# A change to a kernel

A Trainium2 kernel in Tile. Each change is traced through the code before it is run; then its result is given, and at the end why.

## The inputs

From the reference program:

~~~python
D_MODEL = 1024
BATCH = 1
SEQ = 256
DEPTH = 1
DEC_BATCH = 1
DEC_SEQ = 256
PAST_LEN = 128
HEAD_DIM = 64
N_HEADS_A = 8
N_KV_A = 2
WIN_A = 128
DILATED_GROUPS = ((128, 1), (512, 4), (2048, 16))
HB_PER_GROUP = 4
N_HEADS_B = HB_PER_GROUP * len(DILATED_GROUPS)
N_HEADS_M = 4
HEAD_DIM_M = 128
N_MEM = 256
D_FF = 4 * D_MODEL
NUM_BUCKETS = 32
MAX_DIST = 1024
N_BIAS_HEADS = N_HEADS_A + N_HEADS_B
EPS = 1e-6
NEG = -1e30
W_A = N_HEADS_A * HEAD_DIM
W_KV_A = N_KV_A * HEAD_DIM
W_B = N_HEADS_B * HEAD_DIM
W_B_OUT = HB_PER_GROUP * HEAD_DIM
W_M = N_HEADS_M * HEAD_DIM_M
IN_SPLITS = (W_A, W_KV_A, W_KV_A, W_B, W_B, W_B, W_M, D_MODEL, D_MODEL, D_MODEL)
N_IN = sum(IN_SPLITS)
kernel_name = "hybrid_gated_local_dilated_memory_encoder"
_drawn_inputs = setup_inputs
def setup_inputs(seed: int = 0) -> dict:
    key = jax.random.key(seed)
    ks = jax.random.split(key, 20)
    f32 = jnp.float32
    def dense(k, shape):
        return jax.random.normal(k, shape, f32) * (shape[-2] ** -0.5)
    def gain(k, shape):
        return 1.0 + 0.1 * jax.random.normal(k, shape, f32)
    return {
        "x_prompt": jax.random.normal(ks[0], (BATCH, SEQ, D_MODEL), f32),
        "x_sample": jax.random.normal(ks[1], (DEC_BATCH, DEC_SEQ, D_MODEL), f32),
        "mem_prompt": jax.random.normal(ks[2], (BATCH, N_MEM, D_MODEL), f32),
        "mem_sample": jax.random.normal(ks[3], (DEC_BATCH, N_MEM, D_MODEL), f32),
        "rel_bias": 0.5 * jax.random.normal(ks[4], (NUM_BUCKETS, N_BIAS_HEADS), f32),
        "norm1_g": gain(ks[5], (DEPTH, D_MODEL)),
        "w_in": dense(ks[6], (DEPTH, D_MODEL, N_IN)),
        "mem_norm_g": gain(ks[7], (DEPTH, D_MODEL)),
        "w_mem_kv": dense(ks[8], (DEPTH, D_MODEL, 2 * W_M)),
        "sink_logit": 0.5 * jax.random.normal(ks[9], (DEPTH, N_HEADS_A), f32),
        "w_branch_a": dense(ks[10], (DEPTH, W_A, D_MODEL)),
        "w_branch_b": dense(ks[11], (DEPTH, W_B_OUT, D_MODEL)),
        "w_branch_m": dense(ks[12], (DEPTH, W_M, D_MODEL)),
        "w_out": dense(ks[13], (DEPTH, D_MODEL, D_MODEL)),
        "norm2_g": gain(ks[14], (DEPTH, D_MODEL)),
        "w_up": dense(ks[15], (DEPTH, D_MODEL, D_FF)),
        "w_down": dense(ks[16], (DEPTH, D_FF, D_MODEL)),
        "final_norm_g": gain(ks[17], (D_MODEL,)),
    }
def setup_inputs(seed=0):
    import zlib
    import numpy as np
    out = dict(_drawn_inputs(seed))
    spreads = {}
    factors = {'mem_norm_g': 6.249, 'sink_logit': 42.251, 'rel_bias': 3.676}
    for name, (base, spread) in spreads.items():
        noise = np.random.default_rng([zlib.crc32(name.encode()), seed]).standard_normal(out[name].shape)
        drawn = base * np.exp(spread * noise) if base else spread * noise
        out[name] = __import__('jax').numpy.asarray(drawn.astype(out[name].dtype))
    for name, factor in factors.items():
        out[name] = (out[name] * factor).astype(out[name].dtype)
    return out
~~~

## The kernel

This version passes the check below. Parts that the changes do not touch are left out, as marked.

~~~python
import math
from contextlib import ExitStack
import numpy as np
import concourse.bass as bass
import concourse.tile as tile
from concourse import mybir
from concourse._compat import with_exitstack
F32 = mybir.dt.float32
F32R = mybir.dt.float32r
AF = mybir.ActivationFunctionType
ALU = mybir.AluOpType
AX = mybir.AxisListType
P = 128
D = 1024
KD = D // P
T = 512
NT = T // P
S = 256
EPS = 1e-6
NEG = -1e30
DIL = 4
NH_A, NH_B = 8, 4
NPH = 2 * DIL - 1
PH = 128
HD, HD_M = 64, 128
def _t5_bucket(rel):
    half = 16
    ret = (rel > 0).astype(np.int32) * half
    n = np.abs(rel)
    max_exact = half // 2
    large = max_exact + (np.log(np.maximum(n, 1) / max_exact) / np.log(1024 / max_exact)
                         * (half - max_exact)).astype(np.int32)
    large = np.minimum(large, half - 1)
    return (ret + np.where(n < max_exact, n, large)).astype(np.int32)
# ... lines 35 to 50 left out
    def __init__(self, tc, engine):
        self.tc, self.engine = tc, engine
    def __getattr__(self, name):
        method = getattr(self.engine, name)
        def call(*args, **kw):
            return self.tc.keep_in_program_order(method(*args, **kw))
        return call
@with_exitstack
def encoder_kernel(ctx: ExitStack, tc: tile.TileContext, a: dict, out: bass.AP):
    nc = tc.nc
    V, A, E = (InOrder(tc, e) for e in (nc.vector, nc.scalar, nc.tensor))
    G, SP = nc.gpsimd, nc.sync
    sb = ctx.enter_context(tc.tile_pool(name="sb", bufs=1))
    ps = ctx.enter_context(tc.tile_pool(name="ps", bufs=8, space=bass.MemoryType.PSUM))
    dr = ctx.enter_context(tc.tile_pool(name="dr", bufs=1, space=bass.MemoryType.DRAM))
    stages = ExitStack()
    at = [stages.enter_context(tc.tile_pool(name="at", bufs=1))]
    ctx.callback(stages.close)
    cnt = [0]
    def nm(s):
        cnt[0] += 1
        return f"{s}{cnt[0]}"
    def s4(s="s"):
        return sb.tile([P, 2, T], F32R, tag="s4", name=nm(s), bufs=21)
    def h2(s="h", dt=F32):
        return sb.tile([P, T], dt, tag="h2", name=nm(s), bufs=20)
    def bank(s="ps"):
        return ps.tile([P, 512], F32, tag="ps", name=nm(s))
    def const(s, shape, dt=F32):
        return sb.tile(shape, dt, name=s, tag=s, bufs=1)
    def small(s, n, bufs=6):
        return sb.tile([P, n], F32, tag=s, name=nm(s), bufs=bufs)
    def f(x):
        return x.bitcast(F32)
    def wide(s):
        return at[0].tile([P, 512], F32, tag="bias", name=nm(s), bufs=3, padded_shape=[P, 768])
    PHS = ((0, 4), (4, NPH))
# ... lines 88 to 97 left out
    def load_consts():
        SP.dma_start(ident, a["ident"])
        SP.dma_start(tab[0:32], a["rel_bias"])
        SP.dma_start(tab[32:36], a["neg"])
        SP.dma_start(sink, bass.AP(tensor=a["sink"].tensor, offset=a["sink"].offset, ap=[[0, P], [1, NH_A]]))
        for (f0, f1), o in zip(PHS, oh):
            SP.dma_start(o[0:36, :(f1 - f0) * PH], a["onehot"][:, f0 * PH:f1 * PH])
# ... lines 105 to 107 left out
    units = []
    def unit(fn, *srcs):
        units.append((fn, srcs))
    def raw_tile():
        return sb.tile([P, 1024], F32, tag="raw", name=nm("raw"), bufs=2)
    def w_tile():
        return sb.tile([P, 1024], F32R, tag="w", name=nm("w"), bufs=10)
    sub = [V]
    def halves(raw, hi, lo, c):
        A.activation(hi[:, c], raw[:, c], AF.Copy)
        sub[0].tensor_tensor(lo[:, c], raw[:, c], f(hi[:, c]), op=ALU.subtract)
    def chunk(src, n=1024):
        raw, hi, lo = raw_tile(), w_tile(), w_tile()
        SP.dma_start(raw[:, :n], src)
        halves(raw, hi, lo, slice(0, n))
        return hi, lo
    ahead = [1]
    lows = []
    def lower(keep=0):
        for fn in lows[:len(lows) - keep]:
            fn()
        del lows[:len(lows) - keep]
    def run():
        need = [(i, s) for i, (_, srcs) in enumerate(units) for s in srcs]
        got, at = [[] for _ in units], 0
        done = 0
        for i, (fn, srcs) in enumerate(units):
            done += len(srcs)
            for fetch in (True, False):
                while at < min(len(need), done + (0 if fetch else ahead[0])):
                    u, s = need[at]
                    got[u].append(s[0]() if callable(s[0]) else chunk(*s))
                    at += 1
                if fetch:
                    lower()
                    fn(*got[i])
    def mm3(o, wh, wl, xh, xl, first, last, more=False):
        E.matmul(o, wh, xh, start=first, stop=False, skip_group_check=more)
        E.matmul(o, wh, xl, start=False, stop=False, skip_group_check=more)
        E.matmul(o, wl, xh, start=False, stop=last, skip_group_check=more)
    def fm(w, X, o):
        n = len(X)
        for k in range(n):
            c = slice(k * P, (k + 1) * P)
            mm3(o, w[0][:, c], w[1][:, c], X[k][:, 0], X[k][:, 1], k == 0, k == n - 1)
    def tm(X, srcs, n, after):
        kk = KD // len(srcs)
        banks = []
        def step(w, i, ts=range(NT)):
            if i == 0:
                banks.extend(bank() for _ in range(NT))
            for t in ts:
                for j in range(kk):
                    k = i * kk + j
                    c = slice(t * P, (t + 1) * P)
                    wc = slice(j * n, (j + 1) * n)
                    mm3(banks[t][:, :n], X[k][:, 0, c], X[k][:, 1, c], w[0][:, wc], w[1][:, wc],
                        k == 0, k == KD - 1)
                if i == len(srcs) - 1:
                    after(t, banks[t][:, :n])
        return [(lambda w, ts=range(NT), i=i: step(w, i, ts), (src, kk * n)) for i, src in enumerate(srcs)]
    def two(src, hi, lo, scale=None):
        A.activation(hi, src, AF.Copy, scale=1.0 if scale is None else scale)
        if scale is None:
            V.tensor_tensor(lo, src, f(hi), op=ALU.subtract)
        else:
            V.scalar_tensor_tensor(lo, src, scale, f(hi), op0=ALU.mult, op1=ALU.subtract)
    def square(accs, r, k, keep=False):
        q = h2("sq") if keep else r
        A.activation(q, r, AF.Square)
        if k < 2:
            accs.append(q)
        else:
            (G, V)[k % 2].tensor_tensor(accs[k % 2], accs[k % 2], q, op=ALU.add)
# ... lines 182 to 195 left out
    def rows_of(dg):
        p = bank()
        E.matmul(p, ones, dg, start=True, stop=True)
        rf = h2("rf")
        A.activation(rf, p, AF.Copy)
        return rf
    XM, RM, RX, X = [], [], [], []
    MK, MV, mr, pk, xs = [], [], [], [], []
    later = []
    def mem_load(*ks):
        for k in ks:
            r = h2("mr")
            SP.dma_start(r, a["memT"][:, k])
            RM.append(r)
    def mem_split(*ks):
        for k in ks:
            x = s4("m")
            A.activation(x[:, 0], RM[k], AF.Copy, scale=gains[:, 1, k:k + 1])
            V.scalar_tensor_tensor(x[:, 1], RM[k], gains[:, 1, k:k + 1], f(x[:, 0]), op0=ALU.mult,
                                   op1=ALU.subtract)
            XM.append(x)
# ... lines 217 to 229 left out
    def x_load(*ks):
        for k in ks:
            r = h2("xr")
            SP.dma_start(r, a["xT"][:, k])
            RX.append(r)
    def mem_start():
        msq = []
        ws = [(raw_tile() if i < 2 else sb.tile([P, 1024], F32, tag="s4", name=nm("raw"), bufs=21),
               w_tile(), w_tile()) for i in range(3)]
        two = (slice(0, 512), slice(512, 1024))
        both = slice(0, 1024)
        def w_load(i, cs=(both,)):
            for c in cs:
                (SP if i else A).dma_start(ws[i][0][:, c], a["w_mem"][i][:, c])
# ... lines 244 to 275 left out
    def mem_last(w, rp, dg):
        mem_k(w[1:], 3, 1)
        mr.extend((rp, rows_of(dg)))
# ... lines 279 to 281 left out
    def mem_keys():
        for h in range(4):
            m = h2("mk")
            V.tensor_tensor(m, pk[h], mr[1], op=ALU.mult)
            MK.append(m)
    def mem_keys_split():
        for h in range(4):
            x = s4("mk")
            two(MK[h], x[:, 0], x[:, 1])
            MK[h] = x
    unit(mem_keys)
    def mem_v(t, p):
        m = s4("mv")
        two(p, m[:, 0], m[:, 1], mr[0][:, t:t + 1])
        MV.append(m)
    vu = tm(XM, [a["w_mem"][4 + i] for i in range(4)], 512, lambda t, p: later.append(lambda: mem_v(t, p)))
    def x_rows():
        xs.append(rows_of(xs[2][1]))
    def x_split(*ks):
        for k in ks:
            if k < KD:
                r = RX[k]
                V.scalar_tensor_tensor(r, r, gains[:, 0, k:k + 1], xs[3], op0=ALU.mult, op1=ALU.mult)
            if k:
                r, x = RX[k - 1], s4("x")
                A.activation(x[:, 0], r, AF.Copy)
                V.tensor_tensor(x[:, 1], r, f(x[:, 0]), op=ALU.subtract)
                X.append(x)
    def x_squares():
        for k in range(KD):
            square(xs, RX[k], k, True)
    unit(x_squares)
    unit(*vu[0])
    scr = dr.tile([20, NPH, PH], F32, name="scr")
    def tables():
        for (f0, f1), o in zip(PHS, oh):
            w = (f1 - f0) * PH
            p = bank()
            E.matmul(p[0:20, :w], tab, o[0:36, :w], start=True, stop=True)
            ts = wide("tb")
            V.tensor_copy(ts[0:20, :w], p[0:20, :w])
            tbs.append(ts)
    tbs = []
    def spread():
        for (f0, f1), ts in zip(PHS, tbs):
            for ph in range(f0, f1):
                n = 20 if ph == NPH // 2 else 12
                c = slice((ph - f0) * PH, (ph - f0 + 1) * PH)
                G.dma_start(scr[0:n, ph], ts[0:n, c])
    unit(tables)
    unit(lambda: xs.append(rstd_of(xs, "x")))
    held = []
# ... lines 334 to 343 left out
    def bias_rows(dst, h, hstep, nh, ph, nph):
        src = bass.AP(tensor=scr.tensor, offset=scr.offset + (h * NPH + ph) * PH,
                      ap=[[1, 64], [hstep * NPH * PH, nh], [PH, nph], [1, 64]])
        SP.dma_start(dst.rearrange("p h (r j) -> p h r j", j=64), src)
    def sm_tile():
        return at[0].tile([P, 2, 384], F32, tag="sp", name=nm("sp"), bufs=3)
    def bias_tile():
        return at[0].tile([P, 2, 384], F32, tag="bias", name=nm("bias"), bufs=3)
    biases = []
    def fetch_bias(h, dilated):
        bt = bias_tile()
        for rq in range(4):
            i, rl = divmod(rq, 2)
            ro = slice(rl * 64, (rl + 1) * 64)
            bias_rows(bt[ro, i:i + 1, :S], 8 * dilated + h, 1, 1, 3 - rq, 4)
            if dilated:
                bias_rows(bt[ro, i:i + 1, S:].rearrange("p i (g k) -> p (i g) k", g=2), 12 + h, 4, 2, 3, 1)
        biases.append(bt)
    def exps(s, src, w, st, scale=1.0):
        for i in range(2):
            A.activation(s[:, i, :w], src(i), AF.Exp, bias=st[:, i:i + 1], scale=scale,
                         accum_out=st[:, 2 + i:3 + i])
    def norm(s, w, st):
        V.reciprocal(st[:, 6:8], st[:, 2:4])
        G.tensor_tensor(s[:, :, :w], s[:, :, :w], st[:, 6:8].unsqueeze(2).to_broadcast([P, 2, w]), op=ALU.mult)
    def turn(s, k0, n):
        b = bank("tp")
        for k in range(n):
            for i in range(2):
                E.transpose(b[:, (2 * k + i) * P:(2 * k + i + 1) * P], s[:, i, (k0 + k) * P:(k0 + k + 1) * P],
                            ident)
        return b
    OM, OA, OB = [None] * 4, [None] * 4, [None] * 2
    q_m, q_a, k_a, VA, VB, V12, QB = {}, {}, {}, [], [], {}, {}
    HALF = (slice(0, 64), slice(64, 128))
    def att_m(h, b):
        r = {}
        def s0():
            q = q_m[h]
            p = bank("sc").rearrange("p (i k) -> p i k", i=2)
            for i in range(2):
                c, k = slice(b * S + i * P, b * S + (i + 1) * P), slice(b * S, (b + 1) * S)
                mm3(p[:, i], q[:, 0, c], q[:, 1, c], MK[h][:, 0, k], MK[h][:, 1, k], True, True)
            s, st = sm_tile(), small("st", 8)
            sc = HD_M ** -0.5
            V.tensor_reduce(st[:, 4:6], p, axis=AX.X, op=ALU.max)
            V.tensor_scalar(st[:, 0:2], st[:, 4:6], -sc, None, op0=ALU.mult)
            exps(s, lambda i: p[:, i], S, st, sc)
            r["s"], r["norm"] = s, lambda: norm(s, S, st)
        def s1():
            r["t"] = turn_two(r["s"])
        def s2():
            o = bank("o")
            for k in range(2):
                v, c, t = MV[2 * b + k], slice(h * P, (h + 1) * P), r["t"][:, :, k * S:(k + 1) * S]
                mm3(o[:, :S], v[:, 0, c], v[:, 1, c], t[:, 0], t[:, 1], k == 0, k == 1)
            if b == 0:
                OM[h] = s4("om")
            c = slice(b * S, (b + 1) * S)
            two(o[:, :S], OM[h][:, 0, c], OM[h][:, 1, c])
        return s0, lambda: r["norm"](), s1, s2
    def by64(x):
        return x.rearrange("p (r j) -> p r j", j=64)
    def turned(x):
        x = by64(x)
        return bass.AP(tensor=x.tensor, offset=x.offset + 63, ap=[*x.ap[:-1], [-1, 64]])
    def split_q(p, scale):
        QQ = s4("qq")
        for e in range(2):
            A.activation(by64(QQ[HALF[e], e]), turned(p[HALF[e]]), AF.Copy, scale=scale)
        for e in range(2):
            u, l = HALF[e], HALF[1 - e]
            V.scalar_tensor_tensor(by64(QQ[l, e]), turned(p[u]), scale, by64(f(QQ[u, e])), op0=ALU.mult,
                                   op1=ALU.subtract)
        return QQ
    def split_k(p):
        KK, KL = s4("kk"), s4("kl")
        for e in range(2):
            for d in range(2):
                A.activation(KK[HALF[d], e], p[HALF[e]], AF.Copy)
        for e in range(2):
            for d in range(2):
                V.tensor_tensor(KL[HALF[d], e], p[HALF[e]], f(KK[HALF[d], e]), op=ALU.subtract)
        return KK, KL
    def scores(o, QQ, KKL, e, b, i):
        c = slice(b * S + i * P, b * S + (i + 1) * P)
        k = slice(b * S, (b + 1) * S)
        for n, K in enumerate(KKL):
            E.matmul(o, QQ[:, e, c], K[:, e, k], start=(n == 0), stop=(n == 1))
    def turn_two(s):
        t = at[0].tile([P, 2, 512], F32R, tag="pT", name=nm("pT"), bufs=2)
        two(turn(s, 0, 2), t[:, 0], t[:, 1])
        return t
    def values(o, v, t, k, last):
        for n in range(2):
            E.matmul(o, v[k], t[:, n, k * S:(k + 1) * S], start=(k == n == 0), stop=last and n == 1)
    def head_out(o, r, O, e, b):
        if b == 0:
            r["sum"] = h2("sum")
        x = h2("lo")
        A.activation(x[HALF[0], :S], o[HALF[1], :S], AF.Copy)
        V.tensor_tensor(turned(r["sum"][HALF[e], b * S:(b + 1) * S]), by64(o[HALF[0], :S]), by64(x[HALF[0], :S]),
                        op=ALU.add)
        if b:
            h = r["sum"][HALF[e]]
            G.tensor_copy(O[HALF[e], 0], h)
            G.tensor_tensor(O[HALF[e], 1], h, f(O[HALF[e], 0]), op=ALU.subtract)
    def att_a(j, e):
        both = {}
# ... lines 453 to 471 left out
            def s1():
                r["t"] = turn_two(r["s"])
            def s2():
                o = bank("o")
                for k in range(2):
                    values(o[:, :S], [VA[2 * b + i][:, e] for i in range(2)], r["t"], k, k == 1)
                if OA[j] is None:
                    OA[j] = s4("oa")
                head_out(o, both, OA[j], e, b)
# ... lines 481 to 483 left out
        both = {}
# ... lines 485 to 505 left out
            def s1():
                r["t"] = turn_two(r["s"])
                r["t2"] = h2("pT")
                V.tensor_copy(r["t2"][:, :S], turn(r["s"], 2, 1)[:, :S])
            def s2():
                o = bank("o")
                v = [VB[2 * b + k][:, h] for k in range(2)]
                values(o[:, :S], v, r["t"], 0, False)
                for rk in range(4):
                    c = slice(rk * 64, (rk + 1) * 64)
                    E.matmul(o[HALF[0], c], V12[b, rk][:, h * 64:(h + 1) * 64], r["t2"][:, c], start=False,
                             stop=False)
                values(o[:, :S], v, r["t"], 1, True)
                if OB[j] is None:
                    OB[j] = s4("ob")
                head_out(o, both, OB[j], e, b)
            return s0, lambda: r["norm"](), s1, s2
        return [one(b) for b in range(2)]
    def flush(n=2):
        for fn in later[:n]:
            fn()
        del later[:n]
    def proj(src, use):
        def go(w):
            p = bank()
            fm(w, X, p)
            later.append(lambda: use(p))
        return go, (src,)
    QS = HD ** -0.5
    def put(d, k, scale=1.0, query=False):
        def use(p):
            d[k] = h2("q")
            A.activation(by64(d[k]), turned(p) if query else by64(p), AF.Copy, scale=scale)
        return use
    def put_split(d, k, how, *args):
        return lambda p: d.__setitem__(k, how(p, *args))
    def split_m(p):
        x = s4("qm")
        two(p, x[:, 0], x[:, 1])
        return x
# ... lines 546 to 554 left out
    GM = {}
    P_gm = [proj(a["w_g"][ff, 2], put(GM, ff)) for ff in range(KD)]
    def put_v1(t, p):
        if t % 2 == 0:
            va = h2("va", F32R)
            VA.extend(va.rearrange("p (t e n) -> p t e n", t=2, e=2)[:, i] for i in range(2))
        vb = h2("vb", F32R).rearrange("p (h n) -> p h n", h=4)
        VB.append(vb)
        for v, src, n in ((VA[t], p[:, :P], 2), (vb, p[:, P:384], 4)):
            two(src.rearrange("p (h n) -> p h n", h=n), v[:, :, :64], v[:, :, 64:])
    def put_v12(t, p):
        b, i = divmod(t, 2)
        for rl in range(2):
            v = at[0].tile([P, S], F32, tag="v12", name=nm("v12"), bufs=8)
            A.activation(v[HALF[0]], p[HALF[rl], :S], AF.Copy)
            V.tensor_copy(v[HALF[1]], p[HALF[rl], S:])
            V12[b, 2 * i + rl] = v
    def delayed(put):
        return lambda t, p: later.append(lambda: put(t, p))
    P_v1 = tm(X, [a["w_v1"][i] for i in range(4)], 384, delayed(put_v1))
# ... lines 575 to 599 left out
    unit(lambda: sub.__setitem__(0, V))
    while fill:
        unit(*fill.pop(0))
        unit(flush)
    def late_pool():
        stages.close()
        at[0] = stages.enter_context(tc.tile_pool(name="ml", bufs=1))
    def block_tile():
        return at[0].tile([P, 1024], F32, tag="blk", name=nm("blk"), bufs=8)
    SEVEN = ("P1", "P2", "Q5", "Q3", "Q6", "P7", "Q4")
    ONTO = dict(P1="12", Q5="22", Q6="21")
    BANK = dict(P1="a", P2="a", Q5="d", Q3="d", Q6="c", P7="e", Q4="e")
    def halves_of(X, forms):
        u, l = slice(0, S), slice(S, 2 * S)
        kept = {}
        def pair():
            return h2("d").rearrange("p (j t) -> p j t", j=2)
        def put(S, j, d):
            hi, lo = (x[:, 512 * j:512 * j + 512].rearrange("p (j t) -> p j t", j=2) for x in forms[S])
            A.activation(hi, d, AF.Copy)
            V.tensor_tensor(lo, d, f(hi), op=ALU.subtract)
        def less(x, y, out):
            e = pair()
            V.tensor_tensor(e, f(x), f(y), op=ALU.subtract)
            V.tensor_tensor(out, e[:, 0], e[:, 1], op=ALU.add)
        def minus(x, d, out):
            V.tensor_tensor(out, f(x[:, 0]), d, op=ALU.subtract)
            V.tensor_tensor(out, out, f(x[:, 1]), op=ALU.add)
        def s1(j):
            d = kept[1, j] = pair()
            for i in range(2):
                k = 2 * j + i
                less(X[k][:, :, l], X[k + 4][:, :, l], d[:, i])
            put("Q5", j, d)
        def s2(j):
            d = kept[2, j] = pair()
            for i in range(2):
                minus(X[2 * j + i][:, :, u], kept[1, j][:, i], d[:, i])
            put("Q6", j, d)
        def s4_(j):
            d = pair()
            for i in range(2):
                minus(X[2 * j + i + 4][:, :, u], kept[2, j][:, i], d[:, i])
            put("Q3", j, d)
        def s3(j):
            for i in range(2):
                x, d = X[2 * j + i], pair()[:, 0]
                less(x[:, :, u], x[:, :, l], d)
                A.activation(x[:, 0, l], d, AF.Copy)
                V.tensor_tensor(x[:, 1, l], d, f(x[:, 0, l]), op=ALU.subtract)
        return [lambda fn=fn, j=j: fn(j) for fn in (s1, s2, s4_, s3) for j in range(2)]
    def form_of(X, forms, n, k):
        if n in forms:
            return [x[:, k * S:(k + 1) * S] for x in forms[n]]
        kk, c = {"P1": (0, 0), "P2": (4, 0), "P7": (0, S), "Q4": (4, S)}[n]
        return [X[k + kk][:, i, c:c + S] for i in range(2)]
    def seven(X, forms, block, tiles, put):
        t, banks, e = {}, {}, {}
        def by2(x):
            return x.rearrange("p (f n) -> p f n", f=2)
        def load():
            t["T"], t["C"] = tiles()
            SP.dma_start(by2(t["T"]), block("11"))
            SP.dma_start(by2(t["C"]), block("12"))
            G.dma_start(by2(t["C"]), block("22"), accum_op=ALU.add)
        def weights(n):
            hi, lo = w_tile(), w_tile()
            if n in ("P2", "Q3"):
                src = raw_tile()
                SP.dma_start(by2(src), block("21" if n == "P2" else "22"))
            else:
                src = t["C" if n == "P7" else "T"]
            A.activation(hi, src, AF.Copy)
            def low():
                V.tensor_tensor(lo, src, f(hi), op=ALU.subtract)
                if n in ONTO:
                    G.dma_start(by2(src), block(ONTO[n]), accum_op=ALU.add)
            lows.append(low)
            return hi, lo
        def go(n, w):
            new = n in ("P1", "Q5", "Q6", "P7")
            if new:
                banks[BANK[n]] = bank()
            b = banks[BANK[n]]
            for j in range(2):
                for k in range(4):
                    c = slice(j * 512 + k * P, j * 512 + (k + 1) * P)
                    xh, xl = form_of(X, forms, n, k)
                    mm3(b[:, j * S:(j + 1) * S], w[0][:, c], w[1][:, c], xh, xl, new and j == k == 0, k == 3, j > 0 or not new)
            flush(9)
            later.append(lambda: take(n, b))
        def take(n, b):
            def copy(name):
                e[name] = h2("e")
                A.activation(e[name], b, AF.Copy)
            if n == "P1":
                copy("p")
            elif n == "P2":
                put("11", b)
            elif n == "Q5":
                copy("22")
            elif n == "Q3":
                copy("12")
            elif n == "Q6":
                v = e["21"] = h2("e")
                V.tensor_tensor(v, b, e["p"], op=ALU.subtract)
                for m in ("12", "22"):
                    V.tensor_tensor(e[m], e[m], v, op=ALU.add)
                put("12", e["12"])
            elif n == "P7":
                V.tensor_tensor(e["22"], e["22"], b, op=ALU.subtract)
                put("22", e["22"])
            else:
                V.tensor_tensor(e["21"], b, e["21"], op=ALU.subtract)
                put("21", e["21"])
        return load, [(lambda w, n=n: go(n, w), (lambda n=n: weights(n),)) for n in SEVEN]
    MG, wb, sg = [], [], {}
    XF = {}
    def start_late():
        late_pool()
        for n in ("Q5", "Q6", "Q3"):
            XF[n] = [at[0].tile([P, 1024], F32R, tag="blk", name=nm("f"), bufs=8) for _ in range(2)]
    def gates(q, br):
        def block(n):
            k, f0 = int(n[0]) - 1, 4 * q + 2 * (int(n[1]) - 1)
            return a["w_g"][f0:f0 + 2, br, :, k * 512:(k + 1) * 512].rearrange("f p c -> p f c")
        def tiles():
            if q + br == 0:
                return block_tile(), block_tile()
            return [sb.tile([P, 1024], F32, tag="s4", name=nm("wb"), bufs=21) for _ in range(2)]
        def put(n, x):
            o = h2("g") if n == "11" else x
            A.activation(o, x, AF.Sigmoid)
            for j in range(2):
                sg[4 * q + 2 * (int(n[1]) - 1) + j, br, int(n[0]) - 1] = o[:, j * S:(j + 1) * S]
        return seven(X, XF, block, tiles, put)
    def memory_branch(w):
        ff = len(MG)
        A.activation(GM[ff], GM[ff], AF.Sigmoid)
        p = bank()
        fm(w, OM, p)
        MG.append(GM[ff])
        flush(9)
        later.append(lambda: V.tensor_tensor(GM[ff], p, GM[ff], op=ALU.mult))
    def branches(ff, w, *more):
        if more:
            wb[:] = more
        c0 = (ff % 4) * 256
        for br, (wh, wl, O) in enumerate(((*w, OA), (*(x[:, c0:c0 + 256] for x in wb[0]), OB))):
            p = bank()
            fm((wh, wl), O, p)
            flush(9)
            later.append(lambda br=br, p=p: gated(ff, br, p))
    def gated(ff, br, p):
        for i in range(2):
            c, x = slice(i * S, (i + 1) * S), sg[ff, br, i]
            V.tensor_tensor(x, p[:, c], x, op=ALU.mult)
            V.tensor_tensor(MG[ff][:, c], MG[ff][:, c], x, op=ALU.add)
    M = []
    def merge(*ks):
        for k in ks:
            x = s4("mg")
            A.activation(x[:, 0], MG[k], AF.Copy)
            V.tensor_tensor(x[:, 1], MG[k], f(x[:, 0]), op=ALU.subtract)
            M.append(x)
    def half_chunk(src):
        raw, hi, lo = raw_tile(), w_tile(), w_tile()
        SP.dma_start(raw[:, :512], src)
        A.activation(hi[:, :512], raw[:, :512], AF.Copy)
        lows.append(lambda: V.tensor_tensor(lo[:, :512], raw[:, :512], f(hi[:, :512]), op=ALU.subtract))
        return hi[:, :512], lo[:, :512]
    unit(start_late)
    pieces = halves_of(X, XF)
    g4 = {(q, br): gates(q, br) for q in range(2) for br in range(2)}
    for br in range(2):
        unit(g4[0, br][0])
    for ff in range(KD):
        unit(memory_branch, (lambda ff=ff: half_chunk(a["w_bam"][ff][:, 512:]),))
        unit(pieces[ff])
    for q in range(2):
        for n in range(7):
            for br in range(2):
                unit(g4[q, br][1][n][0], g4[q, br][1][n][1])
            if q == 0 and n == 3:
                for br in range(2):
                    unit(g4[1, br][0])
        for ff in range(4 * q, 4 * q + 4):
            unit(lambda *w, ff=ff: branches(ff, *w), (lambda ff=ff: half_chunk(a["w_bam"][ff][:, :512]),),
                 *([(a["w_bb"][q],)] if ff % 4 == 0 else []))
            if ff == 4:
                unit(lambda: merge(*range(4)))
            if ff > 5:
                unit(lambda ff=ff: merge(ff - 2))
    unit(lambda: (flush(9), merge(6, 7)))
    X1, H = [], []
    def out_proj(*ws):
        n = len(ws)
        ps_ = [bank() for _ in ws]
        for ks in (range(KD),) if n == 1 else (range(KD - 2), range(KD - 2, KD)):
            for w, p in zip(ws, ps_):
                for k in ks:
                    c = slice(k * P, (k + 1) * P)
                    mm3(p, w[0][:, c], w[1][:, c], M[k][:, 0], M[k][:, 1], k == 0, k == KD - 1)
        for p in ps_:
            ff = len(H)
            r = h2("xr")
            A.dma_start(r, a["xT"][:, ff])
            V.tensor_tensor(r, p, r, op=ALU.add)
            X1.append(r)
            x = s4("h")
            A.activation(x[:, 0], r, AF.Copy, scale=gains[:, 2, ff:ff + 1])
            V.scalar_tensor_tensor(x[:, 1], r, gains[:, 2, ff:ff + 1], f(x[:, 0]), op0=ALU.mult,
                                   op1=ALU.subtract)
            H.append(x)
    unit(out_proj, *[(a["w_o"][ff],) for ff in range(2)])
    for ff in range(2, KD):
        unit(out_proj, (a["w_o"][ff],))
    NC = 8
# ... lines 818 to 821 left out
    x1d = dr.tile([NT, P, D], F32, name="x1d")
    def turn_x1(t, hh):
        b = bank("tp")
        for i in range(4):
            E.transpose(b[:, i * P:(i + 1) * P], X1[4 * hh + i][:, t * P:(t + 1) * P], ident)
        x = h2("xt")
        A.activation(x, b, AF.Copy)
        A.activation(h2("junk"), b, AF.Square, accum_out=ss[:, t, hh:hh + 1])
        A.dma_start(x1d[t, :, hh * 512:(hh + 1) * 512], x)
    def inv_ms():
        r, n = rr[:, :, 0], rr[:, :, 1]
        V.tensor_tensor(r, ss[:, :, 0], ss[:, :, 1], op=ALU.add)
        V.tensor_scalar(r, r, 1.0 / D, EPS, op0=ALU.mult, op1=ALU.add)
        V.reciprocal(r, r)
        V.tensor_scalar(n, r, -1.0, None, op0=ALU.mult)
    UP, blocks = {}, {}
    up_bank = {}
    def up(w, ff, half):
        if half == 0:
            up_bank[ff] = w, bank()
        w, p = up_bank[ff]
        for k in range(4 * half, 4 * half + 4):
            c = slice(k * P, (k + 1) * P)
            mm3(p, w[0][:, c], w[1][:, c], H[k][:, 0], H[k][:, 1], k == 0, k == KD - 1)
        flush(9)
        if half:
            later.append(lambda: put_up(ff, p))
    def put_up(ff, p):
        c, m = divmod(ff, 4)
        if m % 2 == 0:
            UP[c, m // 2] = sb.tile([P, 2, T], F32, tag="s4", name=nm("u"), bufs=21)
        r, u = h2("r"), UP[c, m // 2][:, m % 2]
        A.activation(r, p, AF.Relu)
        A.activation(u, r, AF.Square)
        if c == NC - 1:
            x = s4("f")
            A.activation(x[:, 0], u, AF.Copy)
            lows.append(lambda: V.tensor_tensor(x[:, 1], u, f(x[:, 0]), op=ALU.subtract))
            LAST.append(x)
    LAST = []
    def block(c, n):
        k, h = ((0, 0), (0, 1), (1, 0), (1, 1))[("11", "12", "21", "22").index(n)]
        return a["w_dn"][c // 2, h, 2 * (c % 2) + k]
    def load_blocks(c):
        if c in blocks:
            return
        t = {n: block_tile() for n in "TC"}
        for n, b in (("T", "11"), ("C", "12")):
            SP.dma_start(t[n], block(c, b))
        G.dma_start(t["C"], block(c, "22"), accum_op=ALU.add)
        blocks[c] = t
    def parts(c, n):
        def go():
            load_blocks(c)
            hi, lo = w_tile(), w_tile()
            if n in ("21", "22"):
                src = raw_tile()
                SP.dma_start(src, block(c, n))
            else:
                src = blocks[c][n[0]]
            A.activation(hi, src, AF.Copy)
            def low():
                V.tensor_tensor(lo, src, f(hi), op=ALU.subtract)
                if n[0] == "T" and n[1:]:
                    G.dma_start(src, block(c, n[1:]), accum_op=ALU.add)
            lows.append(low)
            return hi, lo
        return go
    forms = {}
    def form(c, name):
        lo, hi = UP[c, 0], UP[c, 1]
        A11, A21, A12, A22 = lo[:, :, :S], lo[:, :, S:], hi[:, :, :S], hi[:, :, S:]
        def less(u, v):
            d = h2("f").rearrange("p (j t) -> p j t", j=2)
            V.tensor_tensor(d, u, v, op=ALU.subtract)
            return d
        if name in ("P1", "P2", "Q4"):
            src = {"P1": A11, "P2": A12, "Q4": A22}[name]
        elif name == "Q5":
            src = forms[c, "S1"] = less(A21, A22)
        elif name == "Q3":
            forms[c, "S2"] = less(A11, forms.pop((c, "S1")))
            src = less(A12, forms[c, "S2"])
        elif name == "Q6":
            src = forms.pop((c, "S2"))
        else:
            src = less(A11, A21)
        x = s4("f")
        xh, xl = (x[:, i].rearrange("p (j t) -> p j t", j=2) for i in range(2))
        A.activation(xh, src, AF.Copy)
        lows.append(lambda: V.tensor_tensor(xl, src, f(xh), op=ALU.subtract))
        forms[c, name] = x
    acc, banks = {}, {}
    def add_to(k, i, p, op=ALU.add):
        if (k, i) in acc:
            V.tensor_tensor(acc[k, i], acc[k, i], p, op=op)
        else:
            acc[k, i] = h2("acc")
            A.activation(acc[k, i], p, AF.Copy, scale=1.0 if op == ALU.add else -1.0)
    PRODUCTS = dict(P1=("T12", "a", "V", -1), P2=("21", "a", "11", 1), Q5=("T22", "d", "G", 1),
                    Q6=("T21", "c", "V", 1), P7=("C", "e", "G", -1), Q3=("22", "d", "12", 1), Q4=("T", "e", "21", 1))
    def product(w, c, name):
        _, bk, to, sign = PRODUCTS[name]
        x = forms.pop((c, name))
        new = name in ("P1", "Q5", "Q6", "P7")
        for i in range(2):
            if new:
                banks[bk, i] = bank()
            p = banks[bk, i]
            for j in range(2):
                t = slice(j * S + i * P, j * S + (i + 1) * P)
                k = slice(j * 512, (j + 1) * 512)
                mm3(p, x[:, 0, t], x[:, 1, t], w[0][:, k], w[1][:, k], new and j == 0, j == 1, not new)
        flush(9)
        ps_ = [banks[bk, i] for i in range(2)]
        if c == NC - 2 and to in ("11", "12", "21"):
            later.append(lambda: sum_in(to, lambda i: ps_[i]))
        else:
            later.append(lambda: [add_to(to, i, ps_[i], ALU.add if sign > 0 else ALU.subtract) for i in range(2)])
    xt, gf, kept = {}, [], {}
    def fetch_x1():
        for t in range(NT):
            xt[t] = block_tile().rearrange("p (h n) -> p h n", h=2)
            SP.dma_start(xt[t], x1d[t].rearrange("p (h n) -> p h n", h=2))
        g = sb.tile([P, 2, 512], F32, tag="s4", name=nm("gf"), bufs=21)
        SP.dma_start(g, bass.AP(tensor=a["gf"].tensor, offset=a["gf"].offset, ap=[[0, P], [T, 2], [1, T]]))
        gf.append(g)
    def scaled(y, t, src, less=0):
        V.scalar_tensor_tensor(y, src, rr[:, t, less:less + 1], y, op0=ALU.mult, op1=ALU.add)
    def sum_in(n, src, less=0):
        for i in range(2):
            t = 2 * (n[0] == "2") + i
            scaled(xt[t][:, int(n[1]) - 1], t, src(i), less)
    def combine(n, k, less=0):
        sum_in(n, lambda i: acc[k, i], less)
    def down(p, t, hh, ks, n0=0, n1=512):
        c = slice(t * P, (t + 1) * P)
        for k in ks:
            x, w = LAST[k], kept[k // 2, hh]
            n = slice((k % 2) * 512 + n0, (k % 2) * 512 + n1)
            mm3(p, x[:, 0, c], x[:, 1, c], w[0][:, n], w[1][:, n], k == 0, k == 3)
    def last_down(hh, ts, n0=0, n1=512, part=0):
        flush(9)
        lower()
        ps_ = {t: bank()[:, :n1 - n0] for t in ts}
        for ks in ((0, 1, 2), (3,)) if len(ts) > 1 else (range(4),):
            for t in ts:
                down(ps_[t], t, hh, ks, n0, n1)
        for t in ts:
            later.append(lambda t=t, p=ps_[t]: finish(t, hh, p, n0, n1, hh + part))
        t = ts[-1]
        if hh and not part:
            later.append(lambda: scale_out(t - 1) if t else None)
        if hh and n1 == 512:
            later.append(lambda: factor(t, 2 + part))
        if hh == 0 or t == 0:
            later.append(lambda: gained(t + hh * NT - 1))
    def finish(t, hh, p, n0, n1, at_):
        y = xt[t][:, hh, n0:n1]
        scaled(y, t, p)
        A.activation(h2("junk")[:, n0:n1], y, AF.Square, accum_out=fs[:, t, at_:at_ + 1])
    def gained(t):
        y = xt[t][:, 0]
        V.tensor_tensor(y, y, gf[0][:, 0], op=ALU.mult)
    def factor(t, n):
        r = fr[:, t:t + 1]
        V.tensor_reduce(r, fs[:, t, :n], axis=AX.X, op=ALU.add)
        V.tensor_scalar(r, r, 1.0 / D, EPS, op0=ALU.mult, op1=ALU.add)
        G.tensor_tensor(r, r, mhalf[:, 0:1], op=ALU.pow)
    def scale_out(t):
        r = fr[:, t:t + 1]
        A.activation(xt[t][:, 0], xt[t][:, 0], AF.Copy, scale=r)
        V.scalar_tensor_tensor(xt[t][:, 1], xt[t][:, 1], r, gf[0][:, 1], op0=ALU.mult, op1=ALU.mult)
        for hh in range(2):
            (A, SP)[hh].dma_start(out[t * P:(t + 1) * P, hh * 512:(hh + 1) * 512], xt[t][:, hh])
    HF, u7 = {}, {}
    def start_up():
        for n in ("Q5", "Q6", "Q3"):
            HF[n] = [sb.tile([P, 1024], F32R, tag="s4", name=nm("f"), bufs=21) for _ in range(2)]
    def up_seven(c):
        def block(n):
            k, f0 = int(n[0]) - 1, 4 * c + 2 * (int(n[1]) - 1)
            return a["w_up"][f0:f0 + 2, :, k * 512:(k + 1) * 512].rearrange("f p c -> p f c")
        def put(n, x):
            i, h = int(n[0]) - 1, int(n[1]) - 1
            if (c, h) not in UP and c < NC - 1:
                UP[c, h] = sb.tile([P, 2, T], F32, tag="s4", name=nm("u"), bufs=21)
            r = h2("r") if n == "11" else x
            A.activation(r, x, AF.Relu)
            if c == NC - 1:
                return put_last(i, h, r)
            A.activation(UP[c, h][:, :, i * S:(i + 1) * S], r.rearrange("p (j t) -> p j t", j=2), AF.Square)
        return seven(H, HF, block, lambda: (block_tile(), block_tile()), put)
    def put_last(i, h, r):
        A.activation(r, r, AF.Square)
        if i == 0:
            LAST.extend(s4("f") for _ in range(2))
        for j in range(2):
            x, u, t = LAST[2 * h + j], r[:, j * S:(j + 1) * S], slice(i * S, (i + 1) * S)
            A.activation(x[:, 0, t], u, AF.Copy)
            lows.append(lambda x=x, u=u, t=t: V.tensor_tensor(x[:, 1, t], u, f(x[:, 0, t]), op=ALU.subtract))
    SUMMED = {1: ("12", "12"), 2: ("11", "11"), 3: ("21", "21"), 5: ("12", "V"), 6: ("21", "V", 1), 7: ("22", "G")}
    def make(c, n):
        unit(lambda: form(c, SEVEN[n]))
    def down_unit(c, n):
        for m in ((1, 2) if n == 0 else (n + 2,)):
            if m < 7:
                make(c, m)
        unit(lambda w: product(w, c, SEVEN[n]), (parts(c, PRODUCTS[SEVEN[n]][0]),))
    pieces_up = halves_of(H, HF)
    for h in range(8):
        ff, half = h // 2, h % 2
        unit(lambda *w, ff=ff, half=half: up(w[0] if w else None, ff, half), *([(a["w_up"][ff],)] if half == 0 else []))
        unit(lambda h=h: turn_x1(h % 4, h // 4))
# ... lines 1036 to 1070 left out
        unit(lambda t=t: last_down(0, (t,)))
# ... lines 1072 to 1074 left out
        unit(lambda t=t: last_down(1, (t,)))
    for part in range(2):
        unit(lambda n=part: last_down(1, (3,), 256 * n, 256 * n + 256, n))
    unit(lambda: (flush(9), scale_out(NT - 1)))
    run()
def _tokens(x):
    return x.reshape(S // DIL, DIL, D).transpose(1, 0, 2).reshape(S, D)
def _cols(w, n):
    return w.reshape(KD, P, n, P).transpose(2, 1, 0, 3).reshape(n, P, KD * P)
def _rows(w):
    return w.reshape(4, 2, P, -1).transpose(0, 2, 1, 3).reshape(4, P, -1)
def _layout(i):
    w = i["w_in"][0]
    at = np.cumsum([0, 512, 128, 128, 768, 768, 768, 512, 1024, 1024, 1024])
# ... lines 1089 to 1109 left out
    tiles = []
# ... lines 1111 to 1124 left out
def kernel(**inputs):
# ... lines 1126 to 1129 left out
    for name, v in _layout({k: np.asarray(v) for k, v in inputs.items()}).items():
        arrays["in_" + name] = v
        args[name] = nc.dram_tensor("in_" + name, v.shape, mybir.dt.from_np(v.dtype), kind="ExternalInput").ap()
    out = nc.dram_tensor("out", (T, D), F32, kind="ExternalOutput").ap()
# ... lines 1134 to 1139 left out
~~~

## The check

Each version is built for the chip and then run in the instruction-level simulator with its race detector on. The run must end, and the outputs must be finite and agree with the reference within bounds. A version can fail by a data race, a semaphore race, a deadlock, NaN or inf, wrong values, a read of memory that it has not written, or a refusal by the build. The simulator fills memory that was never written with NaN and refuses most reads of bytes that still belong to an earlier tile. Tile gives a tile its slot at its first write; tiles of one tag take their slots in the order in which the code first writes them, while other ready work may be reordered; a deadlock over slots is found when the kernel is built.

## Change 1, to the kernel above

~~~diff
--- before.py
+++ after.py
@@ -123,10 +123,14 @@
         return hi, lo
     ahead = [1]
     lows = []
-    def lower(keep=0):
-        for fn in lows[:len(lows) - keep]:
-            fn()
-        del lows[:len(lows) - keep]
+    wlows = []
+    soon = []
+    def tick():
+        for todo in (wlows, lows, soon):
+            now = todo[:]
+            todo.clear()
+            for fn in now:
+                fn()
     def run():
         need = [(i, s) for i, (_, srcs) in enumerate(units) for s in srcs]
         got, at = [[] for _ in units], 0
@@ -136,10 +140,11 @@
             for fetch in (True, False):
                 while at < min(len(need), done + (0 if fetch else ahead[0])):
                     u, s = need[at]
+                    while len(wlows) > 1:
+                        wlows.pop(0)()
                     got[u].append(s[0]() if callable(s[0]) else chunk(*s))
                     at += 1
                 if fetch:
-                    lower()
                     fn(*got[i])
     def mm3(o, wh, wl, xh, xl, first, last, more=False):
         E.matmul(o, wh, xh, start=first, stop=False, skip_group_check=more)
@@ -614,10 +619,14 @@
         kept = {}
         def pair():
             return h2("d").rearrange("p (j t) -> p j t", j=2)
+        def parted(d, hi, lo):
+            def upper():
+                A.activation(hi, d, AF.Copy)
+                lows.append(lambda: V.tensor_tensor(lo, d, f(hi), op=ALU.subtract))
+            soon.append(upper)
         def put(S, j, d):
             hi, lo = (x[:, 512 * j:512 * j + 512].rearrange("p (j t) -> p j t", j=2) for x in forms[S])
-            A.activation(hi, d, AF.Copy)
-            V.tensor_tensor(lo, d, f(hi), op=ALU.subtract)
+            parted(d, hi, lo)
         def less(x, y, out):
             e = pair()
             V.tensor_tensor(e, f(x), f(y), op=ALU.subtract)
@@ -645,15 +654,14 @@
             for i in range(2):
                 x, d = X[2 * j + i], pair()[:, 0]
                 less(x[:, :, u], x[:, :, l], d)
-                A.activation(x[:, 0, l], d, AF.Copy)
-                V.tensor_tensor(x[:, 1, l], d, f(x[:, 0, l]), op=ALU.subtract)
+                parted(d, x[:, 0, l], x[:, 1, l])
         return [lambda fn=fn, j=j: fn(j) for fn in (s1, s2, s4_, s3) for j in range(2)]
     def form_of(X, forms, n, k):
         if n in forms:
             return [x[:, k * S:(k + 1) * S] for x in forms[n]]
         kk, c = {"P1": (0, 0), "P2": (4, 0), "P7": (0, S), "Q4": (4, S)}[n]
         return [X[k + kk][:, i, c:c + S] for i in range(2)]
-    def seven(X, forms, block, tiles, put):
+    def seven(X, forms, block, tiles, put, room=lambda n: h2("e")):
         t, banks, e = {}, {}, {}
         def by2(x):
             return x.rearrange("p (f n) -> p f n", f=2)
@@ -674,9 +682,10 @@
                 V.tensor_tensor(lo, src, f(hi), op=ALU.subtract)
                 if n in ONTO:
                     G.dma_start(by2(src), block(ONTO[n]), accum_op=ALU.add)
-            lows.append(low)
+            wlows.append(low)
             return hi, lo
         def go(n, w):
+            tick()
             new = n in ("P1", "Q5", "Q6", "P7")
             if new:
                 banks[BANK[n]] = bank()
@@ -690,7 +699,7 @@
             later.append(lambda: take(n, b))
         def take(n, b):
             def copy(name):
-                e[name] = h2("e")
+                e[name] = room(name)
                 A.activation(e[name], b, AF.Copy)
             if n == "P1":
                 copy("p")
@@ -701,17 +710,17 @@
             elif n == "Q3":
                 copy("12")
             elif n == "Q6":
-                v = e["21"] = h2("e")
+                v = e["21"] = room("21")
                 V.tensor_tensor(v, b, e["p"], op=ALU.subtract)
                 for m in ("12", "22"):
                     V.tensor_tensor(e[m], e[m], v, op=ALU.add)
-                put("12", e["12"])
+                soon.append(lambda: put("12", e["12"]))
             elif n == "P7":
                 V.tensor_tensor(e["22"], e["22"], b, op=ALU.subtract)
-                put("22", e["22"])
+                soon.append(lambda: put("22", e["22"]))
             else:
                 V.tensor_tensor(e["21"], b, e["21"], op=ALU.subtract)
-                put("21", e["21"])
+                soon.append(lambda: put("21", e["21"]))
         return load, [(lambda w, n=n: go(n, w), (lambda n=n: weights(n),)) for n in SEVEN]
     MG, wb, sg = [], [], {}
     XF = {}
@@ -724,16 +733,23 @@
             k, f0 = int(n[0]) - 1, 4 * q + 2 * (int(n[1]) - 1)
             return a["w_g"][f0:f0 + 2, br, :, k * 512:(k + 1) * 512].rearrange("f p c -> p f c")
         def tiles():
-            if q + br == 0:
+            if br == 0:
                 return block_tile(), block_tile()
             return [sb.tile([P, 1024], F32, tag="s4", name=nm("wb"), bufs=21) for _ in range(2)]
+        both = {}
+        def room(n):
+            if n == "p":
+                return h2("e")
+            if n[1] not in both:
+                x = both[n[1]] = sb.tile([P, 2, T], F32, tag="s4", name=nm("g"), bufs=21)
+                for j in range(2):
+                    sg[4 * q + 2 * (int(n[1]) - 1) + j, br] = x[:, :, j * S:(j + 1) * S]
+            return both[n[1]][:, int(n[0]) - 1]
         def put(n, x):
-            o = h2("g") if n == "11" else x
-            A.activation(o, x, AF.Sigmoid)
-            for j in range(2):
-                sg[4 * q + 2 * (int(n[1]) - 1) + j, br, int(n[0]) - 1] = o[:, j * S:(j + 1) * S]
-        return seven(X, XF, block, tiles, put)
+            A.activation(room(n), x, AF.Sigmoid)
+        return seven(X, XF, block, tiles, put, room)
     def memory_branch(w):
+        tick()
         ff = len(MG)
         A.activation(GM[ff], GM[ff], AF.Sigmoid)
         p = bank()
@@ -742,6 +758,7 @@
         flush(9)
         later.append(lambda: V.tensor_tensor(GM[ff], p, GM[ff], op=ALU.mult))
     def branches(ff, w, *more):
+        tick()
         if more:
             wb[:] = more
         c0 = (ff % 4) * 256
@@ -751,10 +768,9 @@
             flush(9)
             later.append(lambda br=br, p=p: gated(ff, br, p))
     def gated(ff, br, p):
-        for i in range(2):
-            c, x = slice(i * S, (i + 1) * S), sg[ff, br, i]
-            V.tensor_tensor(x, p[:, c], x, op=ALU.mult)
-            V.tensor_tensor(MG[ff][:, c], MG[ff][:, c], x, op=ALU.add)
+        x, p, g = sg[ff, br], *(y.rearrange("p (i t) -> p i t", i=2) for y in (p, MG[ff]))
+        V.tensor_tensor(x, p, x, op=ALU.mult)
+        V.tensor_tensor(g, g, x, op=ALU.add)
     M = []
     def merge(*ks):
         for k in ks:
@@ -766,23 +782,27 @@
         raw, hi, lo = raw_tile(), w_tile(), w_tile()
         SP.dma_start(raw[:, :512], src)
         A.activation(hi[:, :512], raw[:, :512], AF.Copy)
-        lows.append(lambda: V.tensor_tensor(lo[:, :512], raw[:, :512], f(hi[:, :512]), op=ALU.subtract))
+        wlows.append(lambda: V.tensor_tensor(lo[:, :512], raw[:, :512], f(hi[:, :512]), op=ALU.subtract))
         return hi[:, :512], lo[:, :512]
     unit(start_late)
     pieces = halves_of(X, XF)
     g4 = {(q, br): gates(q, br) for q in range(2) for br in range(2)}
     for br in range(2):
         unit(g4[0, br][0])
+    for i in range(4):
+        unit(pieces[i])
+        unit(tick)
     for ff in range(KD):
         unit(memory_branch, (lambda ff=ff: half_chunk(a["w_bam"][ff][:, 512:]),))
-        unit(pieces[ff])
+        if ff < 4:
+            unit(pieces[4 + ff])
     for q in range(2):
         for n in range(7):
             for br in range(2):
                 unit(g4[q, br][1][n][0], g4[q, br][1][n][1])
-            if q == 0 and n == 3:
-                for br in range(2):
-                    unit(g4[1, br][0])
+        if q == 0:
+            for br in range(2):
+                unit(g4[1, br][0])
         for ff in range(4 * q, 4 * q + 4):
             unit(lambda *w, ff=ff: branches(ff, *w), (lambda ff=ff: half_chunk(a["w_bam"][ff][:, :512]),),
                  *([(a["w_bb"][q],)] if ff % 4 == 0 else []))
@@ -793,6 +813,7 @@
     unit(lambda: (flush(9), merge(6, 7)))
     X1, H = [], []
     def out_proj(*ws):
+        tick()
         n = len(ws)
         ps_ = [bank() for _ in ws]
         for ks in (range(KD),) if n == 1 else (range(KD - 2), range(KD - 2, KD)):
@@ -837,6 +858,7 @@
     UP, blocks = {}, {}
     up_bank = {}
     def up(w, ff, half):
+        tick()
         if half == 0:
             up_bank[ff] = w, bank()
         w, p = up_bank[ff]
@@ -884,7 +906,7 @@
                 V.tensor_tensor(lo, src, f(hi), op=ALU.subtract)
                 if n[0] == "T" and n[1:]:
                     G.dma_start(src, block(c, n[1:]), accum_op=ALU.add)
-            lows.append(low)
+            wlows.append(low)
             return hi, lo
         return go
     forms = {}
@@ -908,9 +930,11 @@
             src = less(A11, A21)
         x = s4("f")
         xh, xl = (x[:, i].rearrange("p (j t) -> p j t", j=2) for i in range(2))
-        A.activation(xh, src, AF.Copy)
-        lows.append(lambda: V.tensor_tensor(xl, src, f(xh), op=ALU.subtract))
         forms[c, name] = x
+        def upper():
+            A.activation(xh, src, AF.Copy)
+            lows.append(lambda: V.tensor_tensor(xl, src, f(xh), op=ALU.subtract))
+        upper() if name in ("P1", "P2", "Q4") else soon.append(upper)
     acc, banks = {}, {}
     def add_to(k, i, p, op=ALU.add):
         if (k, i) in acc:
@@ -921,6 +945,7 @@
     PRODUCTS = dict(P1=("T12", "a", "V", -1), P2=("21", "a", "11", 1), Q5=("T22", "d", "G", 1),
                     Q6=("T21", "c", "V", 1), P7=("C", "e", "G", -1), Q3=("22", "d", "12", 1), Q4=("T", "e", "21", 1))
     def product(w, c, name):
+        tick()
         _, bk, to, sign = PRODUCTS[name]
         x = forms.pop((c, name))
         new = name in ("P1", "Q5", "Q6", "P7")
@@ -962,7 +987,7 @@
             mm3(p, x[:, 0, c], x[:, 1, c], w[0][:, n], w[1][:, n], k == 0, k == 3)
     def last_down(hh, ts, n0=0, n1=512, part=0):
         flush(9)
-        lower()
+        tick()
         ps_ = {t: bank()[:, :n1 - n0] for t in ts}
         for ks in ((0, 1, 2), (3,)) if len(ts) > 1 else (range(4),):
             for t in ts:
~~~

### Trace

1. The hunks in order.
 - `lower` goes. `wlows`, `soon` and `tick()` arrive, and `tick()` runs `wlows`, then `lows`, then `soon`, clearing each list first.
 - `run` pops `wlows` down to one entry before each fetch and no longer lowers before each unit.
 - `halves_of` gains `parted`, which puts the high half in `soon` and the low half in `lows` (tags `d` in `h2`, `blk`, X and H).
 - `seven` sends weight lows to `wlows`, ticks in `go`, takes output tiles from `room` and defers three `put` calls.
 - `gates` puts T and C of `br == 0` in `blk`, and its outputs in `s4` tiles `[P, 2, T]`. `gated` works on `[P, 2, S]`.
 - Loads and pieces move, and `half_chunk` lows go to `wlows`.
 - `out_proj`, `up`, `product`, `memory_branch`, `branches` and `last_down` tick. `form` defers some highs.

2. Is every weight's low half written before its matmul? `weights`, `parts` and `half_chunk` append to `wlows`. Their consumers `go`, `product`, `memory_branch` and `branches` each begin with `tick()`, before the first `mm3`. `chunk` still runs `halves` at once. The low halves are therefore issued first.

3. T is rewritten by an accumulating DMA inside `low`, and the next form of T must follow it. The T order is P1, Q5, Q6, Q4, with P2, Q3 and P7 between. At each fetch `while len(wlows) > 1` leaves at most the immediately preceding fetch pending. In the gates with two branches the fetches run P1b0, P1b1, P2b0, and so on. By the fetch of P2b0, P1b0's low and its DMA have already been emitted. In a single series taken alone, before Q5 only P2's low can remain. No two neighbouring fetches share a T. The next `A.activation(hi, src, AF.Copy)` is traced after the DMA, so Tile sees the dependency.

4. Does a deferred low jam the `raw` slots, which number two? A third `raw` tile is first written after the low of the tile two before it has been popped. Only the newest raw tile can still be pending, in the other slot. For `w`, the look-ahead fetch follows the unit's function, whose tick has already emitted the current lo, so hi and lo keep nearly their former order among the 10 slots.

5. Pieces for the gates. Pieces 0 to 3 are s1(0), s1(1), s2(0), s2(1), each followed by `unit(tick)`. Trip 0: s1(0) queues its upper; the tick writes the Q5 high half and queues the low. Trip 1's tick writes that low. After trip 3, the Q6 low of j=1 waits for `memory_branch(0)`'s tick. Pieces 4 to 7 follow ff 0 to 3. s3(1) is queued after ff 3, its high runs at ff 4's tick and its low at ff 5's. The first gate product comes after ff 7, so all forms are complete.

6. s3 overwrites `x[:, 0, l]` and `x[:, 1, l]` of X[0..3]. Might a later piece read these while the write is deferred? s3(0) touches X[0], X[1], and s3(1) reads only X[2], X[3]. s1, which reads the old lower halves, is traced earlier, and `memory_branch` multiplies OM, not X. In the up phase the full products at half 0 read H[0..3] and half 1 reads H[4..7]. Delaying the overwrite only moves it away from the earlier readers. The line placing `pieces_up` is left out.

7. Output tiles of the gates. `room("12")` gives `both["2"][:, 0]`, `room("22")` the second half of that tile, and "11" and "21" the two halves of `both["1"]`. `sg[ff, br]` is `x[:, :, j*S:(j+1)*S]`, which is [P, 2, S], index i being n[0]-1 as before. `gated` views p and MG[ff] as "(i t)" with t = 256, so the columns match. The generator reads the old p before the name is rebound. The deferred sigmoid is in place, and after Q6 nothing else alters e["12"].

8. Is the last sigmoid, "21", ahead of `gated`? Q4 of br 0 is taken in the flush of Q4 of br 1, and its put runs at the tick of `branches(0)`. Q4 of br 1 is taken in the first flush of `branches(0)` and waits in `soon`. The second flush there runs only `gated(0, 0, p)`. The tick of `branches(1)` runs the br 1 put, and the next flush runs `gated(0, 1, p)`. The order holds with one tick to spare.

9. Slots of `s4`, 21 in all. At the loads: X 8, OM 4, OA 4, OB 2, and T and C of br 1, which is 20. OM ends with the memory branch, leaving 16; four gate tiles make 20. The q=1 pair is written after the last Q4 low of q=0, so its slots come from releases already traced. In q=1, X, OA, OB, the pair and four new gate tiles are again 20, the q=0 gate tiles ending with `gated` before the first new one is written. Later OA 4, OB 2, gate 4, M 8 make 18.

10. Slots of `blk`, 8 in all: XF 6 plus T and C is 8. For q=1 another pair is wanted, but its load now follows all q=0 products, whose ticks emitted the last T low. `t["T"]` is set before use as well, since the branches' fetches come between the load and the first q=1 weight. On `h2`, the gates now hold fewer tiles: besides GM 8 there are two `p` tiles and a few `d` tiles.

11. The `form` calls that defer are Q5, Q3, Q6 and P7. `down_unit(c, n)` makes form n+2 before product n. Product n's tick writes the high, the low is written by product n+1's tick at the latest, and product n+2 reads. Q5, made at n=0, gets P1's and P2's ticks. P1, P2 and Q4 write the high at once and the low at the product's own tick. `s4` then holds at most 21; deferral delays a first write and adds no form.

12. UP[c, 0][:, :, S:] is now written one tick after the flush of Q4, and the Q5 form reads it. The interleaving of `up_seven(c)` with `down_unit` is in left-out lines. No printed line shows a read before that tick.

13. The last block: `put_last` can run from `soon` inside `last_down`'s tick, leaving its low in `lows` while matmuls follow. Does the first `last_down` read that part? The part is i=1, columns 256 to 511, so t = 2 or 3. `gained(t + hh * NT - 1)` must cover 0 to 3 and never -1. With the printed single-t calls, the first call must end at t=1, so it covers tokens 0 to 255. The next call ticks and writes the low before t=2 reads it.

14. PSUM: the deferred calls read only SBUF tiles, because `take` still evacuates each bank in `flush`. Put "11" reads b at once. Bank lifetimes are unchanged, and the PSUM reads in `gated` use one PSUM operand each, as VectorE allows by the Trainium skill's page "PSUM — Partial Sum Buffer".

15. No printed step gives a failure. The riskiest new access is the Q4-derived data, read soon after two deferrals. For the gates it is closed by `tick()` at the head of `branches`, and for LAST by the next `last_down` tick. What remains open is the left-out up/down interleaving, the exactly full `s4` pool there, and any unseen call of `lower`. The forecast is a pass.

Verdict before the run: it passes the check (chance of passing: 75 in 100).

### Result

The version passed the check. It also gave the right result on a Trainium2 chip.

## Why change 1 passed

A near version deadlocked:

~~~text
DeadlockException: Deadlock detected!
Tile raw573_3141 (needed by I-3144, InstDMACopy from kernel.py::780) is waiting for a slot of tag 'raw' of pool 'sb' (bufs=2); all of that tag's slots are held by raw554_3037, raw566_3095.
If the tiles on a line above must be live at the same time, raise bufs= for their tag or give some of them another tag.
  line 1156, in kernel: with tile.TileContext(nc) as tc:
~~~

From that version to this one:

~~~diff
--- before.py
+++ after.py
@@ -124,7 +124,8 @@
     ahead = [1]
     lows = []
+    wlows = []
     soon = []
     def tick():
-        for todo in (lows, soon):
+        for todo in (wlows, lows, soon):
             now = todo[:]
             todo.clear()
@@ -140,4 +141,6 @@
                 while at < min(len(need), done + (0 if fetch else ahead[0])):
                     u, s = need[at]
+                    while len(wlows) > 1:
+                        wlows.pop(0)()
                     got[u].append(s[0]() if callable(s[0]) else chunk(*s))
                     at += 1
@@ -680,5 +683,5 @@
                 if n in ONTO:
                     G.dma_start(by2(src), block(ONTO[n]), accum_op=ALU.add)
-            lows.append(low)
+            wlows.append(low)
             return hi, lo
         def go(n, w):
@@ -780,5 +783,5 @@
         SP.dma_start(raw[:, :512], src)
         A.activation(hi[:, :512], raw[:, :512], AF.Copy)
-        lows.append(lambda: V.tensor_tensor(lo[:, :512], raw[:, :512], f(hi[:, :512]), op=ALU.subtract))
+        wlows.append(lambda: V.tensor_tensor(lo[:, :512], raw[:, :512], f(hi[:, :512]), op=ALU.subtract))
         return hi[:, :512], lo[:, :512]
     unit(start_late)
@@ -904,5 +907,5 @@
                 if n[0] == "T" and n[1:]:
                     G.dma_start(src, block(c, n[1:]), accum_op=ALU.add)
-            lows.append(low)
+            wlows.append(low)
             return hi, lo
         return go
~~~

The easiest place to break was the two-slot tag `raw`. A slot is free only after the tile's last reader, and for `half_chunk` that reader is the deferred `V.tensor_tensor(lo[:, :512], raw[:, :512], ...)`. The change also removes `lower()` from every unit, so, apart from the pop that it adds to `run`, deferred reads run only in functions that call `tick()`; `proj`'s `go` and `flush` do not.

What keeps it right is `while len(wlows) > 1: wlows.pop(0)()` before every fetch. At most one weight low is left, the newest queued, so at most one old `raw` is still owed a read, and of three consecutive `half_chunk` fetches the third tile's first write follows the read of the first.

The near version queued these reads in `lows` and had no such loop. Its message says `raw573_3141` waits while `raw554_3037` and `raw566_3095` hold both slots; line 780 there is the DMA of `half_chunk`. Likely all three are early `half_chunk` fetches, made while the last `fill` units ran without a tick and with `ahead` raised in a left-out line. The message does not name the owed reads.

The rule comes from the message and the code: a slot cannot pass on while a read coming later in program order still needs it. `tick` also drains `wlows` first, so each weight's low half is issued before its product.

The trace in hindsight. The forecast was right. Step 4 decided it: it put the two `raw` slots against the pop in `run` and closed them correctly.

Step 4 is false in "whose tick has already emitted the current lo": `proj`'s `go` has no `tick()`, and its weights come from `chunk`, which writes the low half at once.

Step 11 is false in "low at the product's own tick" for P1, P2 and Q4. `down_unit` makes form n+2 before product n, and P2 at n = 0, so the lows of P2 and Q4 run at the ticks of P1 and Q6; P1's form is made before `down_unit`, and its low runs at the tick of `up_seven`'s `go` that comes first.

Step 8 is false in "with one tick to spare": the br 1 put runs at the tick of `branches(1)` and `gated(0, 1, p)` in the first flush after it, with no further tick between. The order itself holds.

Steps 6, 12 and 13 rest partly on left-out placement. The pass settles the open doubts about the up/down interleaving and the full `s4` pool for this version; the chip run gave the right result too.

To carry over. When the last read of a staging tile is put off to a queue, check that the queue has run that read before every fetch that reuses the tile's slot, including fetches made ahead by units that do not drain it.
